# Tail of the expert stage and final layer norm: last expert pair's down product, PSUM accumulation of both output halves, and the conditional overflow path

A Trainium2 kernel in Tile, reviewed for correctness before it was run.

## The reference

~~~python
import jax, jax.numpy as jnp
from jax import lax
import numpy as np
D_MODEL = 1024
BATCH = 1
SEQ = 256
DEPTH = 1
A_HEADS = 8
A_HEAD_DIM = 64
IDX_HEADS = 8
IDX_DIM = 64
TOPK_MAX = 256
B_HEADS = 8
Q_LORA = 384
KV_LORA = 256
QK_NOPE = 64
QK_ROPE = 32
V_DIM = 64
ROPE_THETA = 10000.0
Q_BLOCK = 128
N_EXPERTS = 32
TOP_K = 4
D_FF = 1024
SWIGLU_LIMIT = 7.0
SWIGLU_ALPHA = 1.702
DN_ALPHA = (2 * DEPTH) ** 0.25
DN_BETA = (8 * DEPTH) ** -0.25
LN_EPS = 1e-5
RMS_EPS = 1e-6
A_WIDTH = A_HEADS * A_HEAD_DIM
B_WIDTH = B_HEADS * V_DIM
SPLITS = (A_WIDTH, A_WIDTH, A_WIDTH, IDX_HEADS * IDX_DIM, IDX_DIM, IDX_HEADS,
          Q_LORA, KV_LORA, QK_ROPE, 2 * D_MODEL)
D_IN = sum(SPLITS)
kernel_name = "hybrid_dsa_mla_gated_moe_deepnorm"
def layer_norm(x, g, b):
    xf = x.astype(jnp.float32)
    mu = jnp.mean(xf, axis=-1, keepdims=True)
    var = jnp.mean(jnp.square(xf - mu), axis=-1, keepdims=True)
    return ((xf - mu) * lax.rsqrt(var + LN_EPS) * g + b).astype(x.dtype)
def rms_norm(x, g):
    xf = x.astype(jnp.float32)
    return (xf * lax.rsqrt(jnp.mean(jnp.square(xf), -1, keepdims=True) + RMS_EPS) * g).astype(x.dtype)
def rope(x, positions):
    half = x.shape[-1] // 2
    inv_freq = ROPE_THETA ** (-jnp.arange(half, dtype=jnp.float32) / half)
    ang = positions.astype(jnp.float32)[..., None] * inv_freq
    ang = ang.reshape(ang.shape[:2] + (1,) * (x.ndim - 3) + (half,))
    cos, sin = jnp.cos(ang).astype(x.dtype), jnp.sin(ang).astype(x.dtype)
    x1, x2 = x[..., :half], x[..., half:]
    return jnp.concatenate([x1 * cos - x2 * sin, x1 * sin + x2 * cos], axis=-1)
def sweep_query_blocks(block_fn, seq):
    out = lax.map(block_fn, jnp.arange(seq // Q_BLOCK) * Q_BLOCK)
    out = jnp.moveaxis(out, 0, 1)
    return out.reshape((out.shape[0], seq) + out.shape[3:])
def dsa_attention(q, k, v, q_idx, k_idx, w_idx):
    seq = q.shape[1]
    k_sel = min(TOPK_MAX, seq // 4)
    key_pos = jnp.arange(seq)
    scale = A_HEAD_DIM ** -0.5
    idx_scale = IDX_DIM ** -0.5
    w_scale = IDX_HEADS ** -0.5
    def block(start):
        qb = lax.dynamic_slice_in_dim(q, start, Q_BLOCK, axis=1)
        qib = lax.dynamic_slice_in_dim(q_idx, start, Q_BLOCK, axis=1)
        wb = lax.dynamic_slice_in_dim(w_idx, start, Q_BLOCK, axis=1)
        q_pos = start + jnp.arange(Q_BLOCK)
        causal = key_pos[None, :] <= q_pos[:, None]
        rel = jax.nn.relu(jnp.einsum('bthd,bsd->bths', qib, k_idx).astype(jnp.float32) * idx_scale)
        score = jnp.einsum('bths,bth->bts', rel, wb.astype(jnp.float32) * w_scale)
        score = jnp.where(causal[None], score, -jnp.inf)
        _, sel = lax.top_k(score, k_sel)
        valid = sel <= q_pos[None, :, None]
        k_g = jax.vmap(lambda kb, ib: kb[ib])(k, sel)
        v_g = jax.vmap(lambda vb, ib: vb[ib])(v, sel)
        logits = jnp.einsum('bthd,btkhd->bhtk', qb, k_g).astype(jnp.float32) * scale
        logits = jnp.where(valid[:, None], logits, -jnp.inf)
        p = jax.nn.softmax(logits, axis=-1).astype(v.dtype)
        return jnp.einsum('bhtk,btkhd->bthd', p, v_g)
    return sweep_query_blocks(block, seq)
def mla_attention(q_nope, q_rope, k_nope, k_rope, v):
    seq = q_nope.shape[1]
    key_pos = jnp.arange(seq)
    scale = (QK_NOPE + QK_ROPE) ** -0.5
    def block(start):
        qn = lax.dynamic_slice_in_dim(q_nope, start, Q_BLOCK, axis=1)
        qr = lax.dynamic_slice_in_dim(q_rope, start, Q_BLOCK, axis=1)
        q_pos = start + jnp.arange(Q_BLOCK)
        causal = key_pos[None, :] <= q_pos[:, None]
        logits = (jnp.einsum('bthd,bshd->bhts', qn, k_nope)
                  + jnp.einsum('bthd,bsd->bhts', qr, k_rope)).astype(jnp.float32) * scale
        logits = jnp.where(causal[None, None], logits, -jnp.inf)
        p = jax.nn.softmax(logits, axis=-1).astype(v.dtype)
        return jnp.einsum('bhts,bshd->bthd', p, v)
    return sweep_query_blocks(block, seq)
def routed_experts(h, w_router, b_router, w_up, b_up, w_down, b_down):
    bsz, seq, d = h.shape
    t = h.reshape(-1, d)
    logits = (t @ w_router + b_router).astype(jnp.float32)
    top_vals, top_idx = lax.top_k(logits, TOP_K)
    gates = jax.nn.softmax(top_vals, axis=-1)
    combine = jnp.sum(jax.nn.one_hot(top_idx, N_EXPERTS, dtype=jnp.float32) * gates[..., None], axis=1)
    def expert(acc, p):
        wu, bu, wd, bd, c = p
        a = t @ wu + bu
        g = jnp.minimum(a[:, :D_FF], SWIGLU_LIMIT)
        lin = jnp.clip(a[:, D_FF:], -SWIGLU_LIMIT, SWIGLU_LIMIT)
        y = ((lin + 1.0) * (g * jax.nn.sigmoid(SWIGLU_ALPHA * g))) @ wd + bd
        return acc + c[:, None].astype(t.dtype) * y, None
    acc, _ = lax.scan(expert, jnp.zeros_like(t), (w_up, b_up, w_down, b_down, combine.T))
    return acc.reshape(bsz, seq, d)
def setup_inputs(seed: int = 0) -> dict:
    key = jax.random.key(seed)
    ks = jax.random.split(key, 24)
    f32 = jnp.float32
    L = DEPTH
    def nrm(k, shape, scale):
        return jax.random.normal(k, shape, f32) * scale
    x = nrm(ks[0], (BATCH, SEQ, D_MODEL), 1.0)
    start = jax.random.randint(ks[1], (BATCH, 1), 0, 4096, dtype=jnp.int32)
    positions = start + jnp.arange(SEQ, dtype=jnp.int32)[None, :]
    return {
        "x": x,
        "positions": positions,
        "w_in": nrm(ks[2], (L, D_MODEL, D_IN), D_MODEL ** -0.5),
        "b_gate": nrm(ks[3], (L, 2 * D_MODEL), 0.1),
        "rms_cq": 1.0 + nrm(ks[4], (L, Q_LORA), 0.01),
        "rms_ckv": 1.0 + nrm(ks[5], (L, KV_LORA), 0.01),
        "w_uq": nrm(ks[6], (L, Q_LORA, B_HEADS * (QK_NOPE + QK_ROPE)), Q_LORA ** -0.5),
        "w_ukv": nrm(ks[7], (L, KV_LORA, B_HEADS * (QK_NOPE + V_DIM)), KV_LORA ** -0.5),
        "w_o_a": nrm(ks[8], (L, A_WIDTH, D_MODEL), A_WIDTH ** -0.5),
        "w_o_b": nrm(ks[9], (L, B_WIDTH, D_MODEL), B_WIDTH ** -0.5),
        "w_out": nrm(ks[10], (L, D_MODEL, D_MODEL), D_MODEL ** -0.5 * DN_BETA),
        "ln1_g": 1.0 + nrm(ks[11], (L, D_MODEL), 0.01),
        "ln1_b": nrm(ks[12], (L, D_MODEL), 0.01),
        "w_router": nrm(ks[13], (L, D_MODEL, N_EXPERTS), D_MODEL ** -0.5),
        "b_router": nrm(ks[14], (L, N_EXPERTS), 0.01),
        "w_up": nrm(ks[15], (L, N_EXPERTS, D_MODEL, 2 * D_FF), D_MODEL ** -0.5),
        "b_up": nrm(ks[16], (L, N_EXPERTS, 2 * D_FF), 0.01),
        "w_down": nrm(ks[17], (L, N_EXPERTS, D_FF, D_MODEL), D_FF ** -0.5 * DN_BETA),
        "b_down": nrm(ks[18], (L, N_EXPERTS, D_MODEL), 0.01),
        "ln2_g": 1.0 + nrm(ks[19], (L, D_MODEL), 0.01),
        "ln2_b": nrm(ks[20], (L, D_MODEL), 0.01),
    }
def reference(x, positions, w_in, b_gate, rms_cq, rms_ckv, w_uq, w_ukv, w_o_a, w_o_b,
              w_out, ln1_g, ln1_b, w_router, b_router, w_up, b_up, w_down, b_down,
              ln2_g, ln2_b):
    bsz, seq, _ = x.shape
    offsets = [int(o) for o in np.cumsum(SPLITS)[:-1]]
    for l in range(DEPTH):
        z = x @ w_in[l]
        qa, ka, va, qi, ki, wi, cq, ckv, kr, gates = jnp.split(z, offsets, axis=-1)
        qa = rope(qa.reshape(bsz, seq, A_HEADS, A_HEAD_DIM), positions)
        ka = rope(ka.reshape(bsz, seq, A_HEADS, A_HEAD_DIM), positions)
        va = va.reshape(bsz, seq, A_HEADS, A_HEAD_DIM)
        qi = rope(qi.reshape(bsz, seq, IDX_HEADS, IDX_DIM), positions)
        ki = rope(ki, positions)
        o_a = dsa_attention(qa, ka, va, qi, ki, wi).reshape(bsz, seq, A_WIDTH)
        qb = (rms_norm(cq, rms_cq[l]) @ w_uq[l]).reshape(bsz, seq, B_HEADS, QK_NOPE + QK_ROPE)
        q_nope, q_rope = qb[..., :QK_NOPE], rope(qb[..., QK_NOPE:], positions)
        kv = (rms_norm(ckv, rms_ckv[l]) @ w_ukv[l]).reshape(bsz, seq, B_HEADS, QK_NOPE + V_DIM)
        k_nope, v_b = kv[..., :QK_NOPE], kv[..., QK_NOPE:]
        k_rope = rope(kr, positions)
        o_b = mla_attention(q_nope, q_rope, k_nope, k_rope, v_b).reshape(bsz, seq, B_WIDTH)
        g = jax.nn.sigmoid(gates + b_gate[l]).reshape(bsz, seq, 2, D_MODEL)
        mix = g[:, :, 0] * (o_a @ w_o_a[l]) + g[:, :, 1] * (o_b @ w_o_b[l])
        h = layer_norm(DN_ALPHA * x + mix @ w_out[l], ln1_g[l], ln1_b[l])
        ffn = routed_experts(h, w_router[l], b_router[l], w_up[l], b_up[l], w_down[l], b_down[l])
        x = layer_norm(DN_ALPHA * h + ffn, ln2_g[l], ln2_b[l])
    return x
_drawn_inputs = setup_inputs
def setup_inputs(seed=0):
    import zlib
    import numpy as np
    out = dict(_drawn_inputs(seed))
    spreads = {}
    factors = {'b_gate': 4.568,
     'rms_cq': 8.0,
     'rms_ckv': 8.0,
     'ln1_b': 2.691,
     'b_router': 3.155,
     'b_up': 8.0,
     'b_down': 8.0,
     'ln2_g': 5.675,
     'ln2_b': 5.898}
    for name, (base, spread) in spreads.items():
        noise = np.random.default_rng([zlib.crc32(name.encode()), seed]).standard_normal(out[name].shape)
        drawn = base * np.exp(spread * noise) if base else spread * noise
        out[name] = __import__('jax').numpy.asarray(drawn.astype(out[name].dtype))
    for name, factor in factors.items():
        out[name] = (out[name] * factor).astype(out[name].dtype)
    return out
~~~

## The kernel before

This version passed the check below.

Parts that the change does not touch are left out, as marked.

~~~python
import math
from contextlib import ExitStack, nullcontext
import concourse.bass as bass
import concourse.tile as tile
from concourse import mybir
from concourse.bass import ds
from concourse.masks import make_identity
from concourse._compat import with_exitstack
F32 = mybir.dt.float32
F32R = mybir.dt.float32r
BF16 = mybir.dt.bfloat16
EN = mybir.EngineType
I32 = mybir.dt.int32
AF = mybir.ActivationFunctionType
OP = mybir.AluOpType
AX = mybir.AxisListType
PSUM = bass.MemoryType.PSUM
P = 128
D = 1024
T = 256
NT = T // P
KD = D // P
AH, AD = 8, 64
NSEL = 64
BH, QL, KVL, NOPE, ROPE, VD = 8, 384, 256, 64, 32, 64
NE, TOPK, FF = 32, 4, 1024
CAP = 64
NR1, NSP = 7, 3
ALPHA = 2.0 ** 0.25
LN_EPS, RMS_EPS = 1e-5, 1e-6
LIMIT, SW = 7.0, 1.702
OQA, OKA, OVA, OQI, OKI, OWI, OCQ, OCKV, OKR, OG = (
    0, 512, 1024, 1536, 2048, 2112, 2120, 2504, 2760, 2792)
NEG = -3.0e38
BIG = 1.0e30
MAGIC = 12582912.0
# ... lines 37 to 39 left out
PI_IN = 3.1415925
HALF_PI = math.pi / 2
ORDER = """
# ... lines 43 to 47 left out
POOL = "1 4 5 10 14 15 17 18 19 21 22 29 36 38 40 41 43"
FLIP = 1
@with_exitstack
def decoder_layer(ctx: ExitStack, tc: tile.TileContext, A, dbg=None):
    nc = tc.nc
    te, ve, se, ge, sy = nc.tensor, nc.vector, nc.scalar, nc.gpsimd, nc.sync
    cst = ctx.enter_context(tc.tile_pool(name="cst", bufs=1))
    ring1 = tc.alloc_tile_pool(name="ring1", bufs=NR1)
    ps4 = ctx.enter_context(tc.tile_pool(name="ps4", bufs=2, space=PSUM))
    ps2 = ctx.enter_context(tc.tile_pool(name="ps2", bufs=2, space=PSUM))
    ps1 = ctx.enter_context(tc.tile_pool(name="ps1", bufs=2, space=PSUM))
    def pair():
        return ps4.tile([P, 2, 512], F32, name="pair")
    def bank():
        return ps2.tile([P, 512], F32, name="bank")
    def misc():
        return ps1.tile([P, 512], F32, name="misc")
    turn, seq, once = [0], [ring1], []
    def slot(dtype=F32):
# ... lines 67 to 70 left out
        return pool.tile([P, 2048], dtype, name="w")
    def slot2():
        turn[0] += 1
        return seq[(turn[0] - 1) % len(seq)].tile([P, 4096], F32, name="w2")
# ... lines 75 to 80 left out
    pre = tc.alloc_tile_pool(name="pre", bufs=1)
    src = tc.alloc_tile_pool(name="src", bufs=1)
    work = tc.alloc_tile_pool(name="work", bufs=2)
    att = tc.alloc_tile_pool(name="att", bufs=1)
    soon = tc.alloc_tile_pool(name="soon", bufs=1)
# ... lines 86 to 91 left out
    tmp1 = att.tile([P, 4, T], F32, name="tmp1", tag="v", bufs=2)
    tmp2 = att.tile([P, 4, T], F32, name="tmp2", tag="v", bufs=2)
    pos_i = tmp1[:, 0].bitcast(I32)
    cc = cst.tile([P, 5], F32, name="cc")
    sy.dma_start(cc, A["consts"])
    sy.dma_start(pos_i, A["positions"].to_broadcast([P, T]))
    vecs = cst.tile([21, P], F32, name="vecs")
# ... lines 99 to 108 left out
    xh = src.tile([P, KD, T], F32R, name="xh")
    xl = src.tile([P, KD, T], F32R, name="xl")
    flip, spare, aside = [0], [], [int(i) for i in POOL.split()]
    def part(w, a, k, to=None):
        if spare:
            hi, lo = spare[flip[0] % len(spare) if to is None else to]
        else:
            hi, lo = [att.tile([P, 1024], F32R, name=n, bufs=NSP) for n in ("wh", "wl")]
# ... lines 117 to 121 left out
        return [t.rearrange("p (k c) -> p k c", k=k) for t in (hi, lo)]
    def split(src, hi, lo):
        se.copy(hi, src)
        ve.tensor_sub(lo, src, hi.bitcast(F32))
# ... lines 126 to 132 left out
    ident = cst.tile([P, P], F32, name="ident")
    make_identity(nc, ident)
    ones = cst.tile([P, P], F32, name="ones")
    ve.memset(ones, 1.0)
    tri = cst.tile([P, 2, P], BF16, name="tri")
# ... lines 138 to 140 left out
    iota1 = cst.tile([P, P], F32, name="iota1")
    ge.iota(iota1, pattern=[[1, P]], base=1, channel_multiplier=0,
            allow_small_or_imprecise_dtypes=True)
    mhalf = cst.tile([P, 4], F32, name="mhalf")
    ve.memset(mhalf, -0.5)
    warm = cst.tile([P, 1], F32, name="warm")
# ... lines 147 to 154 left out
    vecT = cst.tile([P, 21], F32, name="vecT")
# ... lines 156 to 162 left out
    def rope(ps, n, tab, outs):
        xs = soon.tile([P, 2, T], F32, name="rxs", bufs=1)
        m = soon.tile([P, 2, T], F32, name="rm", bufs=1)
# ... lines 166 to 173 left out
    def rot():
        return soon.tile([P, 2, T], F32, name="rot", bufs=5)
# ... lines 176 to 182 left out
    kim = soon.tile([P, 1, T], F32, name="kim")
    kam = soon.tile([P, 4, T], F32, name="kam")
    kbm = soon.tile([P, 8, T], F32, name="kbm")
# ... lines 186 to 188 left out
    tr_ = soon.tile([P, 2, T], F32, name="tr_")
    trb = att.tile([P, 2, 2, T], F32, name="trb", tag="p1")
    kr_in = work.tile([P, 1, T], F32, name="kr_in", tag="sq")
    wi = soon.tile([P, NT, 8], F32, name="wi")
    mbias, cbias = [[soon.tile([P, (b + 1) * P], F32, name=f"{n}{b}") for b in range(NT)] for n in ("mbias", "cbias")]
    cq = att.tile([P, 10, T], F32R, name="cq", tag="p0")
    ch, cl = cq[:, 0:5], cq[:, 5:10]
    rs = soon.tile([P, NT, 2], F32, name="rs")
    qsc = soon.tile([P, NT, 2], F32, name="qsc")
    rsk = soon.tile([P, T], F32, name="rsk")
# ... lines 199 to 232 left out
    def rope_key():
        kr = work.tile([P, T], F32, name="kr", tag="sq")
# ... lines 235 to 239 left out
        wiT = work.tile([64, T], F32, name="wiT", tag="sq")
# ... lines 241 to 263 left out
    def index_scores(b, g):
        S = (b + 1) * P
        if g == 0:
            held["sc", b] = soon.tile([P, T], F32, name="sc", bufs=2)
        sc, qi = held["sc", b], held["qi", g]
        bg = scores(b, S, lambda r: qi[rows_of(r), r // 2], lambda r: kim[rows_of(r), 0])
        rel = work.tile([P, 4, T], F32, name="rel", tag="pr", bufs=4)
# ... lines 271 to 279 left out
    def selection(b):
        S = (b + 1) * P
# ... lines 282 to 284 left out
        for _ in range(NSEL // 8):
            m8 = work.tile([P, 8], F32, name="m8")
# ... lines 287 to 296 left out
    def latent(i):
# ... lines 298 to 303 left out
        sq = held["sq", i] = work.tile([P, T], F32, name="sq")
# ... lines 305 to 310 left out
    def latent_norms():
# ... lines 312 to 319 left out
        dg = held["dg"] = soon.tile([P, NT, P], F32, name="dg")
# ... lines 321 to 349 left out
    def value_b(b):
        if b == 0:
            held["vb"] = att.tile([P, NT, 512], F32, name="vb", tag="v", bufs=2)
# ... lines 353 to 357 left out
    def values_a():
        held["va"] = va = att.tile([P, NT, 512], F32, name="va", tag="v", bufs=2)
# ... lines 360 to 371 left out
    def softmax(name, b, q, k, bias, scale):
        S = (b + 1) * P
        bg = scores(b, S, q, k)
        pr = held[name] = work.tile([P, 4, T], F32, name="pr", bufs=4)
        st = work.tile([P, 4, 4], F32, name="st")
# ... lines 377 to 394 left out
    def turned(br, g, b):
        if g == b == 0:
            held["to", br] = [att.tile([P, 10, T], F32, name="pT0", tag="p0")[:, :8], att.tile([P, 8, P], F32, name="pT1", tag="p1"),
                              pre.tile([P, 4, T], F32R, name=br + "h"), pre.tile([P, 4, T], F32R, name=br + "l")]
# ... lines 399 to 415 left out
    def gates(j, a):
        if a == 0:
            held["g", j] = bank().rearrange("p (a t) -> p a t", a=2), pre.tile([P, 2, T], F32, name="gT", bufs=KD), load(16 + j + j // 2, 2)
# ... lines 419 to 453 left out
    per = ctx.enter_context(tc.tile_pool(name="per", bufs=1, reuse_waits="tile", side="right"))
    moe = ctx.enter_context(tc.tile_pool(name="moe", bufs=1, reuse_waits="tile", side="right"))
    ring2 = tc.alloc_tile_pool(name="ring2", bufs=1, reuse_waits="tile", side="right")
    xrows = tc.alloc_tile_pool(name="xrows", bufs=1, reuse_waits="tile", side="right")
# ... lines 458 to 460 left out
    spare.append(pieces(per.tile([P, 2, 1024], F32R, name="sh", tag="h")))
    lnv = per.tile([96, P], F32, name="lnv")
    for n in range(3):
        sy.dma_start(lnv[32 * n:32 * n + 32], A["norms"])
    br = per.tile([NE, 1], F32, name="br")
    sy.dma_start(br, A["b_router"].rearrange("(a b) -> a b", b=1))
    brd = per.tile([NE, NE], F32, name="brd")
    ve.tensor_scalar(brd, ident[:NE, :NE], br, None, op0=OP.mult)
    lnx = per.tile([P, 16], F32, name="lnx")
    sy.dma_start(lnx, A["ln1_up"])
    wr = per.tile([P, KD, NE], F32, name="wr", tag="wr")
# ... lines 472 to 476 left out
    def bias_parts(name, g, out, raw=None):
        if raw is None:
            raw = per.tile([96, 512], F32, name="braw")
# ... lines 480 to 491 left out
    bdn = per.tile([96, 2, 512], BF16, name="bdown")
    def next_bup(g, raw=None):
        bup[g] = per.tile([96, 512], BF16, name="bup", bufs=3)
        bias_parts("up", g, bup[g], raw)
    lnp = per.tile([96, P], BF16, name="lnp")
    pick = per.tile([96, 32], BF16, name="pick")
    for i in range(3):
        ve.tensor_copy(pick[32 * i:32 * i + 32], ident[32 * i:32 * i + 32, 32 * i:32 * i + 32])
    fold = per.tile([P, NE], F32, name="fold")
    for i in range(4):
        ve.tensor_copy(fold[32 * i:32 * i + 32], ident[32 * i:32 * i + 32, 32 * i:32 * i + 32])
    spare.append(pieces(moe.tile([P, 2, 1024], F32R, name="sy", tag="y")))
    spare.append(pieces(per.tile([P, 2, 1024], F32R, name="sacc", tag="acc")))
    def router_tables():
        pt = misc()
        te.transpose(pt[:, :32], lnv[:32], ident[:32, :32])
        lnT = per.tile([P, 32], F32, name="lnT")
# ... lines 509 to 511 left out
        wg = per.tile([P, KD, NE], F32, name="wg")
        ge.tensor_mul(wg, wr, lnT[:, 0:8, None].to_broadcast([P, KD, NE]))
        ge.tensor_mul(wr, wr, lnT[:, 8:16, None].to_broadcast([P, KD, NE]))
        part_sums = per.tile([P, 2, NE], F32, name="part_sums")
# ... lines 516 to 521 left out
        rt = per.tile([P, 2, NE], F32, name="rt")
        ve.tensor_scalar(rt[:, 0], pt[:, :NE], -1.0, None, op0=OP.mult)
        ve.tensor_copy(rt[:, 1], pt[:, NE:2 * NE])
        return wg, rt, lnT
    def half(c):
        return slice(512 * c, 512 * c + 512)
    uo = [pair() for _ in range(NT)]
# ... lines 529 to 540 left out
    for j in range(KD):
# ... lines 542 to 558 left out
        if j == 3:
            xr = xrows.tile([P, NT, D], F32, name="xr")
            for b in range(NT):
                sy.dma_start(xr[:, b, :], A["x"][b * P:(b + 1) * P, :])
        m = [moe.tile([P, T], F32R, name="m" + n, tag="pm" if n == "h" else "pgT", bufs=2) for n in "hl"]
        split(t[:, 0], *m)
        mixed_h[j % 2], mixed_l[j % 2] = m
        if j == 1:
            next_bup(0)
            raws = [moe.tile([96, 512], F32, name="raw", tag="xg", bufs=2) for _ in range(2)]
# ... lines 569 to 576 left out
    def bn(src, b, c):
        if c == 0:
            stats[b] = moe.tile([P, 2, 6], F32, name="bs", bufs=2)
        ve.bn_stats(out=stats[b][:, c], in_=src)
    def moments(b):
        mv = moe.tile([P, 2], F32, name="mv", bufs=2)
        ve.bn_aggr(out=mv, in_=stats[b])
        rstd = moe.tile([P, 1], F32, name="rstd", bufs=2)
        ve.tensor_scalar(rstd, mv[:, 1:2], LN_EPS, None, op0=OP.add)
        rsqrt(rstd, rstd)
        return mv[:, 0:1], rstd
    def center(dst, src, c, mean, gb):
        ve.scalar_tensor_tensor(dst, src, mean, gb(0, c), op0=OP.subtract, op1=OP.mult)
    def scale(dst, c, rstd, gb):
        ve.scalar_tensor_tensor(dst, dst, rstd, gb(1, c), op0=OP.mult, op1=OP.add)
    def shift_of(mean, rstd):
        shift = moe.tile([P, 1], F32, name="shift", bufs=2)
        ge.tensor_mul(shift, mean, rstd)
        ge.tensor_scalar(shift, shift, -1.0, None, op0=OP.mult)
        return shift
    def scale_shift_aside(dst, c, gb):
        ge.tensor_mul(dst, dst, gb(0, c))
        ge.tensor_add(dst, dst, gb(1, c))
    stats = [None] * NT
    h = per.tile([P, NT, D], F32, name="h")
    lgb = [misc() for _ in range(NT)]
    lgp = [t[:, T:T + NE] for t in lgb]
    uT = moe.tile([P, KD, T], F32, name="uT", tag="y")
    lg = per.tile([P, NT, NE + 4], F32, name="lg")
    ve.memset(lg[:, :, NE:], 3.0e38)
    msk = per.tile([P, NT, NE], BF16, name="msk")
    gate = per.tile([P, NT, NE], F32, name="gate")
# ... lines 609 to 619 left out
    def sum_logits(b):
        s4 = moe.tile([P, P], F32, name="s4", tag="pgT", bufs=2)
        se.copy(s4, lgb[b][:, :P])
        te.matmul(lgp[b], s4, fold, start=True, stop=True)
    def choose(b, mean, rstd):
        ve.scalar_tensor_tensor(lg[:, b, :NE], rt[:, 0], mean, lgp[b], op0=OP.mult, op1=OP.add)
        ve.scalar_tensor_tensor(lg[:, b, :NE], lg[:, b, :NE], rstd, rt[:, 1], op0=OP.mult, op1=OP.add)
        m8 = per.tile([P, 8], F32, name="m8", bufs=2)
        ve.max(out=m8, in_=lg[:, b])
        rep = moe.tile([P, NE + 4], F32, name="rep", bufs=2)
# ... lines 630 to 632 left out
    def gates_of(b, m8):
        sm = moe.tile([P, 4], F32, name="sm", bufs=2)
# ... lines 635 to 640 left out
    def select(e0):
        pm = moe.tile([P, NT, 2, CAP], F32, name="pm", bufs=2)
# ... lines 643 to 645 left out
        return pm
    def shift_scale(dst, src, k, act):
        if act:
            se.activation(dst, src, AF.Identity, bias=lnx[:, 8 + k:9 + k], scale=lnx[:, k:k + 1])
# ... lines 650 to 661 left out
    def gathered(pt, kk, act):
        xg = moe.tile([P, 4, P], F32, name="xg", bufs=2)
        for k4 in range(4):
            shift_scale(xg[:, k4], pt[:, k4], 4 * kk + k4, act(k4))
        return xg
    def put_bias(out, rows, n, stride):
        for i in range(2):
            m = n + stride * i
            te.matmul(out[64 * i:64 * i + 64], pick[:, m:m + 1].to_broadcast([96, CAP]), rows, start=True, stop=False)
    def bias_up(ea, up):
        for c in range(4):
            put_bias(up[c % 2][:, c // 2], bup[ea // 8], 4 * (ea % 8) + c, 4)
            yield
    slot1 = per.tile([P, NT, NE], F32, name="slot1")
    nblk_i = per.tile([P, NE + 1], I32, name="nblk_i")
    def count_blocks():
        pc = bank()[:, :NE]
        te.matmul(pc, tri[:, 1], msk[:, 0], start=True, stop=False)
        te.matmul(pc, tri[:, 1], msk[:, 1], start=False, stop=True)
        cnt = per.tile([P, NE], F32, name="cnt")
        ve.tensor_copy(cnt, pc)
        nblk = per.tile([P, NE + 1], F32, name="nblk")
        ve.tensor_scalar(nblk[:, :NE], cnt, 0.5, None, op0=OP.is_gt)
        for i in range(1, T // CAP):
            ve.scalar_tensor_tensor(nblk[:, :NE], cnt, CAP * i + 0.5, nblk[:, :NE], op0=OP.is_gt, op1=OP.add)
        ve.reduce_max(out=nblk[:, NE:NE + 1], in_=nblk[:, :NE], axis=AX.X)
        ve.tensor_copy(nblk_i, nblk)
    with tc.manual_schedule(engines={EN.PE, EN.DVE, EN.Activation}):
        hb = lambda b, c: h[:, b, half(c)]
        w_out(KD - 1, 0, w)
        for c in range(2):
# ... lines 693 to 698 left out
        for c in range(2):
            bn(hb(0, c), 0, c)
        st = [moments(0)]
        for c in range(2):
            logits(0, c)
        for c in range(2):
            transpose_u(1, c)
        for c in range(2):
            bn(hb(1, c), 1, c)
        st.append(moments(1))
        sum_logits(0)
        for c in range(2):
            logits(1, c)
        shift = [shift_of(*m) for m in st]
        keep = bank()
        def idle_work(n):
            for _ in range(n):
                te.matmul(keep, tri[:96, 1], bup[0], start=True, stop=True)
        def normalise(b, c):
            se.activation(hb(b, c), hb(b, c), AF.Identity, bias=shift[b], scale=st[b][1])
        up0 = [pair(), pair()]
        fill = bias_up(0, up0)
        next(fill)
        next(fill)
        sum_logits(1)
        idle_work(4)
        top = [choose(b, *st[b]) for b in range(NT)]
        normalise(0, 0)
        normalise(1, 0)
        pr = bank()
        te.matmul(pr[:, 0:NE], tri[:, 0], msk[:, 0], start=True, stop=True)
        te.matmul(pr[:, NE:2 * NE], tri[:, 1], msk[:, 0], start=True, stop=False)
        for _ in fill:
            pass
        idle_work(2)
        te.matmul(pr[:, NE:2 * NE], tri[:, 0], msk[:, 1], start=False, stop=True)
        idle_work(4)
        ve.scalar_tensor_tensor(slot1, pr[:, :2 * NE].rearrange("p (b e) -> p b e", b=NT), 1.0, msk,
                                op0=OP.add, op1=OP.mult)
        pm0 = select(0)
        xg0 = moe.tile([P, 4, P], F32, name="xg", bufs=2)
# ... lines 740 to 748 left out
    acc = per.tile([P, NT, D], F32, name="acc")
# ... lines 750 to 752 left out
    def home(name, side):
        return ctx.enter_context(tc.tile_pool(name=name, bufs=1, reuse_waits="tile", side=side))
# ... lines 755 to 757 left out
    rings(*((p, 1) for p in homes))
    def add_rows(b, c, ps):
        ve.tensor_add(acc[:, b, half(c)], acc[:, b, half(c)], ps)
    def sigmoid(up, c, y):
        se.activation(y[:, 1, half(c)], up[c][:, 0], AF.Sigmoid, scale=SW)
    def swiglu(up, c, y):
        li, sg = y[:, 0, half(c)], y[:, 1, half(c)]
        ve.tensor_scalar(li, up[c][:, 1], LIMIT + 1.0, 1.0 - LIMIT, op0=OP.min, op1=OP.max)
        ve.scalar_tensor_tensor(sg, up[c][:, 0], LIMIT, sg, op0=OP.min, op1=OP.mult)
        ve.scalar_tensor_tensor(li, sg, LIMIT / (1.0 + math.exp(-SW * LIMIT)), li, op0=OP.min, op1=OP.mult)
    def transpose_y(y, q, room):
        aT = y[:, 1].rearrange("p (j s) -> p j s", j=8)
        yv = y[:, 0].rearrange("s (a p i) -> s a i p", a=2, i=4)
        pt = room.rearrange("p (j s) -> p j s", j=4)
        for j in range(4):
            te.transpose(pt[:, j], yv[:, q, j, :], ident)
        se.copy(aT[:, 4 * q:4 * q + 4], pt)
        return aT
    def up_view(e):
        return A["w_up"][e].rearrange("(k p i) f -> p k (i f)", p=P, i=2)
    def down_view(e):
        return A["w_down"][e].rearrange("(a p i) f -> p a (i f)", p=P, i=4)
    def spread(v, c, ps, last=True):
        for a in range(4):
            j = 8 * v + 4 * c + a
            te.matmul(ps[:, a * P:(a + 1) * P], pick[:, j:j + 1].to_broadcast([96, P]), lnp,
                      start=(a == 0), stop=(last and a == 3))
        return ps
    def last_norm(at):
        for i in range(4):
            se.copy(at[:, i], spread(2 + i // 2, i % 2, misc()))
        return at
    def scaled_residual():
        for c in range(2):
            g = spread(0, c, misc())
            for b in range(NT):
                ve.scalar_tensor_tensor(acc[:, b, half(c)], h[:, b, half(c)], ALPHA, g, op0=OP.mult, op1=OP.mult)
    def halves_of(t):
        return t[:, :2048], t[:, 2048:]
# ... lines 797 to 803 left out
    parts_at = [acc.rearrange("p b d -> p (b d)"), moe.tile([P, 2048], F32, name="wy", tag="y")]
# ... lines 805 to 808 left out
    for n, (f, e, k) in enumerate(ahead + [(fetch_down, 0, 0), (fetch_down, 1, 0), (fetch_down, 0, 1)]):
# ... lines 810 to 812 left out
        if n == 2:
            bup[3] = per.tile([96, 512], BF16, name="bup3", tag="wr")
            bias_parts("up", 3, bup[3])
    early[fetch_up, 1, KD // 2 - 1] = parts_at
    def fetch(f, e, k):
        return early.pop((f, e, k)) if (f, e, k) in early else f(e, k, slot2())
    def parts(y, dn, gs, c):
        se.activation(y[:, 0, half(c)], dn[c], AF.Copy, scale=gs)
        ve.scalar_tensor_tensor(y[:, 1, half(c)], dn[c], gs, y[:, 0, half(c)].bitcast(F32),
                                op0=OP.mult, op1=OP.subtract)
    def parts_of(dn, gs):
        y = moe.tile([P, 2, FF], F32R, name="yp", tag="y")
        for c in range(2):
            parts(y, dn, gs, c)
        return y
    def scatter(out, b, c, pT, y, start, stop=True):
        for a in range(2):
            te.matmul(out, pT[:, b, :], y[:, a, half(c)], start=(start and a == 0), stop=(stop and a == 1))
    def slots_of(ea, pm):
        pT = moe.tile([P, NT, P], F32R, name="pgT", bufs=2)
        gs = moe.tile([P, 1], F32, name="gsl", bufs=2)
        pt = bank()
        for b in range(NT):
            te.transpose(pt[:, P * b:P * b + P], pm[:, b].rearrange("p e s -> p (e s)"), ident)
        for b in range(NT):
            te.matmul(pt[:, 2 * P:2 * P + 2], pm[:, b].rearrange("p e s -> p (e s)"), gate[:, b, ea:ea + 2],
                      start=(b == 0), stop=(b == NT - 1))
        se.copy(pT, pt[:, :2 * P].rearrange("p (b t) -> p b t", b=NT))
        for i in range(2):
            ve.tensor_copy(gs[64 * i:64 * i + 64], pt[64 * i:64 * i + 64, 2 * P + i:2 * P + i + 1])
        return pT, gs
    def add_scattered(ea, b, pT, y):
        for c in range(2):
            pa = misc()
            if ea == 0:
                spread(1, c, pa, last=False)
            scatter(pa, b, c, pT, y, ea > 0)
            add_rows(b, c, pa)
    order = tc.manual_schedule(engines={EN.PE, EN.DVE, EN.Activation})
    with order:
        pm, up, xg = pm0, up0, [xg0, None]
        before = None
        def up_products(up, ws, k):
            for c in range(4):
                for i in range(2):
                    te.matmul(up[c % 2][64 * i:64 * i + 64, c // 2], xg[k // 4][:, k % 4, 64 * i:64 * i + 64],
                              ws[i][:, 512 * c:512 * c + 512], start=False, stop=(k == KD - 1))
        def down_products(dn, aT, ws, a, cs=(0, 1), js=(0, 1)):
            for c in cs:
                for j in js:
                    for i in range(2):
                        te.matmul(dn[c][64 * i:64 * i + 64, :], aT[:, 2 * a + j, 64 * i:64 * i + 64],
                                  ws[i][:, D * j + 512 * c:D * j + 512 * c + 512], start=False, stop=(a == 3 and j == 1))
        def bias_down(ea, dn, c):
            put_bias(dn[c], bdn[:, ea // 16], 2 * (ea % 16) + c, 2)
        for ea in range(0, NE - 4, 2):
            for k in range(KD):
                if ea == 0 and k == 2:
                    xg[1] = gathered(gather(pm, 1), 1, lambda k4: k4 % 2 == 0)
                if k % 2 == 0:
                    ws = [fetch(fetch_up, ea + i, k // 2) for i in range(2)]
                up_products(up, [w[k % 2] for w in ws], k)
                if ea == 0 and k == 4:
                    count_blocks()
                if k in (1, 2) and before:
                    add_scattered(ea - 2, k - 1, *before)
                if k == 3:
                    next_pm = select(ea + 2)
                if k == 4:
                    pT, gs = slots_of(ea, pm)
            y = moe.tile([P, 2, FF], F32, name="y")
            for c in range(2):
                sigmoid(up, c, y)
            swiglu(up, 0, y)
            next_a = gather(next_pm, 0)
            dn = [bank(), bank()]
            aT = transpose_y(y, 0, misc())
            xg = [gathered(next_a, 0, lambda k4: True), None]
            swiglu(up, 1, y)
            for c in range(2):
                bias_down(ea, dn, c)
            for a in range(4):
                if a % 2 == 0:
                    ws = [fetch(fetch_down, ea + i, a // 2) for i in range(2)]
                down_products(dn, aT, [w[a % 2] for w in ws], a)
                if a == 0:
                    transpose_y(y, 1, misc())
                    xg[1] = gathered(gather(next_pm, 1), 1, lambda k4: False)
                    if ea == 0:
                        scaled_residual()
            y = parts_of(dn, gs)
            before = pT, y
            pm, up = next_pm, [pair(), pair()]
            for _ in bias_up(ea + 2, up):
                pass
        ea, eb = NE - 4, NE - 2
        kept = seq[turn[0] % len(seq):] + seq[:turn[0] % len(seq)]
        gb2, yb = halves_of(kept.pop(0).tile([P, 4096], F32, name="w2"))
        gb2, yb = gb2.rearrange("p (v n) -> p v n", v=4), yb.rearrange("p (a n) -> p a n", a=2)
        seq[:], turn[0] = kept, 0
        def fetch_halves(view, p, k, to, which=(0, 1)):
# ... lines 914 to 923 left out
        for k in range(KD // 2):
            fetch_halves(up_view, eb, k, wup)
        for p in (ea, eb):
            for a in range(2):
                fetch_halves(down_view, p, a, wdn, (0,) if (p, a) == (eb, 1) else (0, 1))
        for c, js in ((0, slice(0, 2)), (1, slice(0, 1)), (1, slice(1, 2))):
            for e in (eb, eb + 1):
                to, of = [t.rearrange("p (j f) -> p j f", j=2)[:, js, half(c)] for t in
                          (wdn[e, 1][1], halves_of(down_view(e)[:, 1])[1])]
                sy.dma_start(to, of)
        ups = lambda p, k: [wup[p + i, k // 2][k % 2] for i in range(2)]
        downs = lambda p, a: [wdn[p + i, a // 2][a % 2] for i in range(2)]
        for k in range(KD):
            up_products(up, ups(ea, k), k)
            if k in (1, 2):
                add_scattered(ea - 2, k - 1, *before)
            if k == 3:
                next_pm = select(eb)
            if k == 4:
                slots_a = slots_of(ea, pm)
            if k == 5:
                last_norm(gb2)
        y = moe.tile([P, 2, FF], F32, name="y")
        for c in range(2):
            sigmoid(up, c, y)
        swiglu(up, 0, y)
        next_a = gather(next_pm, 0)
        aT = transpose_y(y, 0, misc())
        xg = [gathered(next_a, 0, lambda k4: True), None]
        swiglu(up, 1, y)
        next_a = gather(next_pm, 1)
        up = [pair(), pair()]
        for _ in bias_up(eb, up):
            pass
        xg[1] = gathered(next_a, 1, lambda k4: False)
        for k in range(KD):
            up_products(up, ups(eb, k), k)
            if k == 0:
                transpose_y(y, 1, misc())
            if k == 4:
                slots_b = slots_of(eb, next_pm)
            if k == 5:
                second = [misc() for _ in range(NT)]
                for b in range(NT):
                    te.matmul(second[b], ident, acc[:, b, half(1)], start=True, stop=False)
        for c in range(2):
            sigmoid(up, c, yb)
            swiglu(up, c, yb)
        dn = [bank(), bank()]
        for c in range(2):
            bias_down(ea, dn, c)
        down_products(dn, aT, downs(ea, 0), 0)
        room = pair()
        aTb = transpose_y(yb, 0, room[:, 0])
        down_products(dn, aT, downs(ea, 1), 1)
        transpose_y(yb, 1, room[:, 1])
        for a in (2, 3):
            down_products(dn, aT, downs(ea, a), a)
        y = parts_of(dn, slots_a[1])
        dn = [pair()[:, 0], room[:, 0]]
        for c in range(2):
            bias_down(eb, dn, c)
        pT, gs = slots_b
        for a in range(3):
            down_products(dn, aTb, downs(eb, a), a)
            if a == 0:
                first = [bank() for _ in range(NT)]
                for b in range(NT):
                    scatter(first[b], b, 0, slots_a[0], y, True, False)
                    scatter(second[b], b, 1, slots_a[0], y, False, False)
        yp = moe.tile([P, 2, FF], F32R, name="yp", tag="y")
        down_products(dn, aTb, downs(eb, 3), 3, (0,))
        parts(yp, dn, gs, 0)
        down_products(dn, aTb, downs(eb, 3), 3, (1,), (0,))
        for b in range(NT):
            scatter(first[b], b, 0, pT, yp, False)
            add_rows(b, 0, first[b])
            bn(acc[:, b, half(0)], b, 0)
        down_products(dn, aTb, downs(eb, 3), 3, (1,), (1,))
        quarters = [slice(512 + 256 * q, 768 + 256 * q) for q in range(2)]
        for q in range(2):
            se.activation(yp[:, 0, quarters[q]], dn[1][:, 256 * q:256 * q + 256], AF.Copy, scale=gs)
            ve.scalar_tensor_tensor(yp[:, 1, quarters[q]], dn[1][:, 256 * q:256 * q + 256], gs,
                                    yp[:, 0, quarters[q]].bitcast(F32), op0=OP.mult, op1=OP.subtract)
        for q, a in ((0, 0), (1, 0), (0, 1), (1, 1)):
            for b in range(NT):
                te.matmul(second[b][:, 256 * q:256 * q + 256], pT[:, b, :], yp[:, a, quarters[q]],
                          start=False, stop=(q == a == 1))
    def final(src, at):
        gb = lambda i, c: at[:, 2 * i + c]
        rows = slot2()[:, :2048].rearrange("p (b d) -> p b d", b=NT)
        dst = lambda b, c: rows[:, b, half(c)]
        bn(src(0, 1), 0, 1)
        st = [moments(0)]
        bn(src(1, 1), 1, 1)
        shift = shift_of(*st[0])
        se.activation(dst(0, 1), src(0, 1), AF.Identity, bias=shift, scale=st[0][1])
        scale_shift_aside(dst(0, 1), 1, gb)
        st.append(moments(1))
        center(dst(0, 0), src(0, 0), 0, st[0][0], gb)
        scale(dst(0, 0), 0, st[0][1], gb)
        for c in range(2):
            center(dst(1, c), src(1, c), c, st[1][0], gb)
            scale(dst(1, c), c, st[1][1], gb)
        for b, c in ((0, 0), (1, 0), (0, 1), (1, 1)):
            sy.dma_start(A["out"][b * P:(b + 1) * P, half(c)], dst(b, c))
    with tc.manual_schedule(engines={EN.PE, EN.DVE, EN.Activation}):
        final(lambda b, c: second[b] if c else acc[:, b, half(0)], gb2)
        for b in range(NT):
            se.copy(acc[:, b, half(1)], second[b])
    def more(e, base):
        sl = moe.tile([P, NT], F32, name="sl")
        gt = moe.tile([P, NT], F32, name="gt")
        ve.tensor_copy(sl, slot1[:, :, ds(e, 1)].rearrange("p b o -> p (b o)"))
        ve.tensor_copy(gt, gate[:, :, ds(e, 1)].rearrange("p b o -> p (b o)"))
        bu = slot2()[0:1, :2048]
        sy.dma_start(bu, A["b_up"][ds(e, 1), :])
        bd = slot2()[0:1, :D]
        sy.dma_start(bd, A["b_down"][ds(e, 1), :])
        ve.tensor_scalar(sl, sl, float(base), None, op0=OP.subtract)
        ve.tensor_scalar(bu[:, D:], bu[:, D:], 1.0, None, op0=OP.add)
        pm, pg = [moe.tile([P, NT, P], F32, name=n, tag="pm", bufs=2) for n in ("pm", "pg")]
        for b in range(NT):
            ve.tensor_scalar(pm[:, b], iota1, sl[:, b:b + 1], None, op0=OP.is_equal)
            ve.tensor_scalar(pg[:, b], pm[:, b], gt[:, b:b + 1], None, op0=OP.mult)
        xgs = []
        for kk in range(KD // 4):
            xg = moe.tile([P, 4, P], F32, name="xg", bufs=2)
            xgs.append(xg)
            pt = misc().rearrange("p (k s) -> p k s", k=4)
            for k4 in range(4):
                k = 4 * kk + k4
                for b in range(NT):
                    te.matmul(pt[:, k4], columns(b, k), pm[:, b], start=(b == 0), stop=(b == NT - 1))
            for k4 in range(4):
                shift_scale(xg[:, k4], pt[:, k4], 4 * kk + k4, k4 % 2 == 0)
        pt = misc().rearrange("p (b t) -> p b t", b=4)
        for b in range(NT):
            te.transpose(pt[:, b], pg[:, b], ident)
        pgT = moe.tile([P, NT, P], F32, name="pgT", bufs=2)
        se.copy(pgT, pt[:, :NT])
        up = [pair(), pair()]
        for c in range(4):
            te.matmul(up[c % 2][:, c // 2], ones[0:1, :], bu[:, 512 * c:512 * c + 512], start=True, stop=False)
        for k in range(KD):
            if k % 2 == 0:
# ... lines 1070 to 1072 left out
            for c in range(4):
                te.matmul(up[c % 2][:, c // 2], xgs[k // 4][:, k % 4], t[:, 512 * c:512 * c + 512], start=False, stop=(k == KD - 1))
        y = moe.tile([P, 2, FF], F32, name="y")
        for c in range(2):
            sigmoid(up, c, y)
            swiglu(up, c, y)
        for q in range(2):
            aT = transpose_y(y, q, misc())
        dn = [bank(), bank()]
        for c in range(2):
            te.matmul(dn[c], ones[0:1, :], bd[:, 512 * c:512 * c + 512], start=True, stop=False)
        for a in range(4):
            if a % 2 == 0:
                t2 = slot2()
                sy.dma_start(t2, w_dn_rows[ds(e * 2 + a // 2, 1)].rearrange("a p f -> p (a f)"))
            t = halves_of(t2)[a % 2]
            for j in range(2):
                for c in range(2):
                    te.matmul(dn[c], aT[:, 2 * a + j], t[:, D * j + 512 * c:D * j + 512 * c + 512],
                              start=False, stop=(a == 3 and j == 1))
        for c in range(2):
            se.copy(y[:, 0, 512 * c:512 * c + 512], dn[c])
        for b in range(NT):
            for c in range(2):
                pa = misc()
                te.matmul(pa, pgT[:, b, :], y[:, 0, 512 * c:512 * c + 512], start=True, stop=True)
                add_rows(b, c, pa)
    w_up_rows = A["w_up"].rearrange("e (k p i) f -> (e k) p (i f)", p=P, i=2)
    w_dn_rows = A["w_down"].rearrange("e (a p i) f -> (e a) p (i f)", p=P, i=4)
    most = nc.values_load(nblk_i[0:1, NE:NE + 1], min_val=0, max_val=T // CAP)
    with tc.If(most > 1):
        with tc.For_i(0, NE, 1) as e:
            blocks = nc.values_load(nblk_i[0:1, ds(e, 1)], min_val=0, max_val=T // CAP)
            with tc.If(blocks > 1):
                more(e, CAP)
            with tc.If(blocks > 3):
                more(e, 3 * CAP)
        at = slot2()[:, :2048].rearrange("p (v n) -> p v n", v=4)
        for b in range(NT):
            bn(acc[:, b, half(0)], b, 0)
        final(lambda b, c: acc[:, b, half(c)], last_norm(at))
_INS = ["x", "positions", "b_gate", "rms_cq", "rms_ckv", "ln1_g", "ln1_b", "w_router", "b_router",
        "w_up", "b_up", "w_down", "b_down", "ln2_g", "ln2_b"]
def _pack(inputs):
    import numpy as np
    w_in, w_uq, w_ukv = (np.asarray(inputs[n])[0] for n in ("w_in", "w_uq", "w_ukv"))
    def rows(w):
        return w.reshape(w.shape[0] // P, P, -1).transpose(1, 0, 2)
    def flat(*parts):
        b = np.concatenate([a.reshape(P, -1) for a in parts], axis=1)
        out = np.zeros((P, 2048), b.dtype)
        out[:, :b.shape[1]] = b
        return out
    r = lambda a, n: list(range(a, a + n))
    wi, uq, ukv = rows(w_in), rows(w_uq), rows(w_ukv)
    oa, ob, out = (rows(np.asarray(inputs[n])[0]) for n in ("w_o_a", "w_o_b", "w_out"))
    mixed = [c for a in range(2) for half in range(2) for c in r(32 * half + 16 * a, 16)]
    def two(base, c):
        return wi[:, :, [base + 64 * h + d for h in (2 * c, 2 * c + 1) for d in mixed]]
    def pair(base, g):
        return flat(two(base, 2 * g), two(base, 2 * g + 1))
    w8 = np.zeros((P, KD, P), wi.dtype)
# ... lines 1135 to 1137 left out
    blocks = [flat(wi[:, :, 2 * [OKI + d for d in mixed]], w8)]
    blocks += [pair(OQI, g) for g in range(2)]
    lat = [wi[:, :, OCQ + P * i:OCQ + P * i + P] for i in range(5)]
    blocks += [flat(*lat[2 * i:2 * i + 2]) for i in range(3)]
# ... lines 1142 to 1149 left out
    for g in range(2):
        blocks += [pair(OQA, g), pair(OKA, g)]
    blocks += [flat(wi[:, 4 * i:4 * i + 4, OVA:OVA + 512]) for i in range(2)]
    for m in range(4):
# ... lines 1154 to 1158 left out
def _layout(inputs):
    import numpy as np
    arrays = {}
    for name in _INS:
        a = np.ascontiguousarray(inputs[name])
        arrays[name] = a if name == "positions" else a.reshape(a.shape[1:])
    arrays["norms"] = np.stack([arrays.pop(n) for n in ("ln1_g", "ln1_b", "ln2_g", "ln2_b")]).reshape(32, P)
    ln1 = np.stack([np.asarray(inputs[n]).reshape(KD // 2, P, 2) for n in ("ln1_g", "ln1_b")])
# ... lines 1167 to 1179 left out
def kernel(**inputs):
    import concourse.bacc as bacc
    from concourse.bass_utils import run_bass_kernel_spmd
    nc = bacc.Bacc("TRN2", target_bir_lowering=False, num_devices=1)
    arrays = _layout(inputs)
    A = {n: nc.dram_tensor(n, a.shape, mybir.dt.from_np(a.dtype), kind="ExternalInput").ap()
         for n, a in arrays.items()}
    A["out"] = nc.dram_tensor("out", (T, D), F32, kind="ExternalOutput").ap()
    with tile.TileContext(nc, schedule_with_timeline_sim=True) as tc:
        decoder_layer(tc, A)
    r = run_bass_kernel_spmd(nc, [arrays], core_ids=[0])
    return r.results[0]["out"].reshape(1, T, D)
~~~

## The change

The change shortens the serial tail after the last pair of experts. Both halves of the residual-plus-experts sum now accumulate in PSUM (`first` and `second`, each seeded by an identity matmul of `acc`), so the vector adds into `acc` leave the critical path. The last down product is cut into one 512-column span and two 256-column spans in separate banks, so scaling and splitting can start on each span separately. The final norm moves one scale-and-shift to the PE, as a diagonal matmul on top of a preloaded `ln2_b`, and the copies back to `acc` run only when an expert overflows its 64 slots.

~~~diff
--- before.py
+++ after.py
@@ -976,62 +976,83 @@
         room = pair()
         aTb = transpose_y(yb, 0, room[:, 0])
         down_products(dn, aT, downs(ea, 1), 1)
         transpose_y(yb, 1, room[:, 1])
-        for a in (2, 3):
-            down_products(dn, aT, downs(ea, a), a)
+        sums = pair()
+        first = [sums[:, b] for b in range(NT)]
+        down_products(dn, aT, downs(ea, 2), 2)
+        for b in range(NT):
+            te.matmul(first[b], ident, acc[:, b, half(0)], start=True, stop=False)
+        down_products(dn, aT, downs(ea, 3), 3)
         y = parts_of(dn, slots_a[1])
-        dn = [pair()[:, 0], room[:, 0]]
-        for c in range(2):
-            bias_down(eb, dn, c)
+        spans = [slice(0, 512), slice(512, 768), slice(768, 1024)]
+        dn = [room[:, 0]] + [bank()[:, :256] for _ in range(2)]
+        def begin(n):
+            for i in range(2):
+                m = 2 * (eb % 16) + 2 * i + (n > 0)
+                rows = bdn[:, eb // 16, spans[n].start % 512:(spans[n].stop - 1) % 512 + 1]
+                te.matmul(dn[n][64 * i:64 * i + 64], pick[:, m:m + 1].to_broadcast([96, CAP]), rows,
+                          start=True, stop=False)
+        def last_products(a, ns=range(3), js=(0, 1)):
+            ws = downs(eb, a)
+            for n in ns:
+                if a == 0:
+                    begin(n)
+                for j in js:
+                    for i in range(2):
+                        te.matmul(dn[n][64 * i:64 * i + 64], aTb[:, 2 * a + j, 64 * i:64 * i + 64],
+                                  ws[i][:, D * j + spans[n].start:D * j + spans[n].stop], start=False,
+                                  stop=(a == 3 and j == 1))
         pT, gs = slots_b
-        for a in range(3):
-            down_products(dn, aTb, downs(eb, a), a)
-            if a == 0:
-                first = [bank() for _ in range(NT)]
-                for b in range(NT):
-                    scatter(first[b], b, 0, slots_a[0], y, True, False)
-                    scatter(second[b], b, 1, slots_a[0], y, False, False)
+        last_products(0)
+        for c in range(2):
+            for b in range(NT):
+                scatter((first, second)[c][b], b, c, slots_a[0], y, False, False)
+        last_products(1)
+        last_products(2)
         yp = moe.tile([P, 2, FF], F32R, name="yp", tag="y")
-        down_products(dn, aTb, downs(eb, 3), 3, (0,))
-        parts(yp, dn, gs, 0)
-        down_products(dn, aTb, downs(eb, 3), 3, (1,), (0,))
+        def split_rows(n):
+            at = spans[n]
+            se.activation(yp[:, 0, at], dn[n], AF.Copy, scale=gs)
+            ve.scalar_tensor_tensor(yp[:, 1, at], dn[n], gs, yp[:, 0, at].bitcast(F32), op0=OP.mult, op1=OP.subtract)
+        last_products(3, (0,))
+        split_rows(0)
+        last_products(3, (1, 2), (0,))
+        last_products(3, (1, 2), (1,))
+        for n in (1, 2):
+            split_rows(n)
         for b in range(NT):
             scatter(first[b], b, 0, pT, yp, False)
-            add_rows(b, 0, first[b])
-            bn(acc[:, b, half(0)], b, 0)
-        down_products(dn, aTb, downs(eb, 3), 3, (1,), (1,))
-        quarters = [slice(512 + 256 * q, 768 + 256 * q) for q in range(2)]
-        for q in range(2):
-            se.activation(yp[:, 0, quarters[q]], dn[1][:, 256 * q:256 * q + 256], AF.Copy, scale=gs)
-            ve.scalar_tensor_tensor(yp[:, 1, quarters[q]], dn[1][:, 256 * q:256 * q + 256], gs,
-                                    yp[:, 0, quarters[q]].bitcast(F32), op0=OP.mult, op1=OP.subtract)
-        for q, a in ((0, 0), (1, 0), (0, 1), (1, 1)):
+        for b in range(NT):
+            bn(first[b], b, 0)
+        for n, a in ((1, 0), (2, 0), (1, 1), (2, 1)):
             for b in range(NT):
-                te.matmul(second[b][:, 256 * q:256 * q + 256], pT[:, b, :], yp[:, a, quarters[q]],
-                          start=False, stop=(q == a == 1))
-    def final(src, at):
+                te.matmul(second[b][:, 256 * n - 256:256 * n], pT[:, b, :], yp[:, a, spans[n]],
+                          start=False, stop=(n == 2 and a == 1))
+    def final(src, at, ps):
         gb = lambda i, c: at[:, 2 * i + c]
         rows = slot2()[:, :2048].rearrange("p (b d) -> p b d", b=NT)
         dst = lambda b, c: rows[:, b, half(c)]
+        spread(3, 1, ps, last=False)
         bn(src(0, 1), 0, 1)
         st = [moments(0)]
         bn(src(1, 1), 1, 1)
         shift = shift_of(*st[0])
-        se.activation(dst(0, 1), src(0, 1), AF.Identity, bias=shift, scale=st[0][1])
-        scale_shift_aside(dst(0, 1), 1, gb)
+        se.activation(dst(0, 0), src(0, 0), AF.Identity, bias=shift, scale=st[0][1])
+        scale_shift_aside(dst(0, 0), 0, gb)
         st.append(moments(1))
-        center(dst(0, 0), src(0, 0), 0, st[0][0], gb)
-        scale(dst(0, 0), 0, st[0][1], gb)
+        center(dst(0, 1), src(0, 1), 1, st[0][0], gb)
+        dg = moe.tile([P, P], F32, name="dg", tag="pgT", bufs=2)
+        ve.tensor_scalar(dg, ident, st[0][1], None, op0=OP.mult)
+        te.matmul(ps, dg, dst(0, 1), start=False, stop=True)
         for c in range(2):
             center(dst(1, c), src(1, c), c, st[1][0], gb)
             scale(dst(1, c), c, st[1][1], gb)
-        for b, c in ((0, 0), (1, 0), (0, 1), (1, 1)):
+        se.copy(dst(0, 1), ps)
+        for b, c in ((1, 0), (0, 1), (0, 0), (1, 1)):
             sy.dma_start(A["out"][b * P:(b + 1) * P, half(c)], dst(b, c))
     with tc.manual_schedule(engines={EN.PE, EN.DVE, EN.Activation}):
-        final(lambda b, c: second[b] if c else acc[:, b, half(0)], gb2)
-        for b in range(NT):
-            se.copy(acc[:, b, half(1)], second[b])
+        final(lambda b, c: (first, second)[c][b], gb2, room[:, 1])
     def more(e, base):
         sl = moe.tile([P, NT], F32, name="sl")
         gt = moe.tile([P, NT], F32, name="gt")
         ve.tensor_copy(sl, slot1[:, :, ds(e, 1)].rearrange("p b o -> p (b o)"))
@@ -1100,8 +1121,11 @@
     w_up_rows = A["w_up"].rearrange("e (k p i) f -> (e k) p (i f)", p=P, i=2)
     w_dn_rows = A["w_down"].rearrange("e (a p i) f -> (e a) p (i f)", p=P, i=4)
     most = nc.values_load(nblk_i[0:1, NE:NE + 1], min_val=0, max_val=T // CAP)
     with tc.If(most > 1):
+        for b in range(NT):
+            se.copy(acc[:, b, half(0)], first[b])
+            se.copy(acc[:, b, half(1)], second[b])
         with tc.For_i(0, NE, 1) as e:
             blocks = nc.values_load(nblk_i[0:1, ds(e, 1)], min_val=0, max_val=T // CAP)
             with tc.If(blocks > 1):
                 more(e, CAP)
@@ -1109,9 +1133,9 @@
                 more(e, 3 * CAP)
         at = slot2()[:, :2048].rearrange("p (v n) -> p v n", v=4)
         for b in range(NT):
             bn(acc[:, b, half(0)], b, 0)
-        final(lambda b, c: acc[:, b, half(c)], last_norm(at))
+        final(lambda b, c: acc[:, b, half(c)], last_norm(at), misc())
 _INS = ["x", "positions", "b_gate", "rms_cq", "rms_ckv", "ln1_g", "ln1_b", "w_router", "b_router",
         "w_up", "b_up", "w_down", "b_down", "ln2_g", "ln2_b"]
 def _pack(inputs):
     import numpy as np
~~~

## The check

The check is the build for the chip, then a run in the instruction-level simulator with its race detector on. The run must end, and the outputs must be finite and agree with the reference within bounds. The ways it can end:

A. it passes
B. a data race: two accesses to the same memory (SBUF, PSUM or DRAM) that nothing orders, a PSUM bank conflict among them
C. a semaphore race: a wait that different increments can meet, or an increment or clear that is not ordered with a wait and can change what the wait sees
D. deadlock or hang: instructions wait on each other for ever, whether the build finds the cycle, the simulator stops, or the run times out
E. NaN or inf turns up in an output or on the way
F. wrong values: finite, but they differ from the reference by more than the check allows
G. a read of memory that was never written or still holds another tile's data, or an access out of bounds
H. the build refuses the kernel: no space, an operand or instruction that the hardware rules do not allow, or a check of the builder such as low-precision accumulation
I. the chip stops the program with an error

## The review, before the run

**PSUM slots.** There are two `pair`, two `bank` and two `misc` slots, eight banks in all.
- `second` holds both `misc` slots from k == 5.
- `room` takes the slot of `up[0]`, and `sums = pair()` takes that of `up[1]`. The last reader of `up[1]` is `swiglu(up, 1, yb)`. The second `transpose_y` on `yb` already needs that result, and it precedes the first write of `first` in PE order.
- The new `bank()[:, :256]` pair follows the old `dn` pair, whose last readers are in `parts_of`. `begin(1)` and `begin(2)` therefore wait on ACT and DVE work that needs only earlier PE work. No cycle.
- `dn[0] = room[:, 0]` and `ps = room[:, 1]` are written after the ACT copies of the two transposes, and they are separate banks.

**Accumulation bits.** The Trainium skill's PSUM page says a start clears the bits of the whole bank on the quadrants written.
- Each `dn[n]` has its own bank. `begin` starts partitions 0–63 and then 64–127, which are disjoint quadrants.
- `first[0]` and `first[1]` are the two banks of `sums`, each started once by the identity matmul. All scatters into them use `start=False`.
- `spread(3, 1, ps, last=False)` starts only at a == 0, and the next three column blocks overwrite on clear bits. The `dg` matmul then adds over all 512 columns. `add_scattered` already uses this pattern.

**Indices.** In `begin`, m = 2·14 + 2i + (n > 0), so 28 to 31. This equals the old `put_bias` index with c = n > 0. Row slices are 0:512, 0:256 and 256:512. Weight columns `D * j + spans[n].start` tile the old 512-column ranges exactly. `second[b][:, 256 * n - 256:256 * n]` gives 0:256 and 256:512. `spread(3, 1)` picks rows 28–31 of `norms`, the second half of `ln2_b`.

**SBUF reuse.** `yp` shares tag `y` with the previous parts, whose scatters are all emitted before its first write. `dg` under tag `pgT` (two slots) replaces `slots_a[0]`, last read by those scatters. `se.copy(dst(0, 1), ps)` overwrites an operand of the `dg` matmul, but it also reads that matmul's output.

**Engine order.** DVE runs the splits, then `bn(first[b])`, `bn(second[0])`, the moments, `center` and `dg`. PE needs only the splits and, last, `dg` and `dst(0, 1)`. ACT waits on `shift`, and then on that matmul. No cycle in the manual order.

**Numerics.** `acc` passes through an fp32 identity, as `second` already did. The result is (x − mean)·g·rstd + b in fp32. With about 32 tokens per expert and a capacity of 64, `most > 1` is unlikely to be taken on drawn data.

**Least trusted place.** The copies now sit under `with tc.If(most > 1):` and are the last readers of `first` and `second`. Both tiles are allocated outside.
- Until those copies, `second` owns both `misc` slots and `sums` owns one of two `pair` slots.
- Inside the same If, `more` asks for `misc()` several times and for `up = [pair(), pair()]`, and `last_norm(at)` asks for `misc()` again.
- If the release of an outer tile is placed in the If after its copies, the slots free up and everything fits.
- If the release is placed in the allocating block, after the If as a unit, then 0 of 2 `misc` and 1 of 2 `pair` slots are free. The build would then find a slot deadlock even though the branch is never run.
- The earlier version freed `second` before the If, so it gives no precedent. Nothing in the code settles this point.

The rest closes. The copies come first in the branch and a release follows from a tile's accessors, so building is judged slightly more likely than not.

A 0.52, B 0.04, C 0.01, D 0.32, E 0.01, F 0.03, G 0.02, H 0.04, I 0.01

Forecast: A

## The result

The version deadlocked.

~~~text
DeadlockException: Deadlock detected!
Tile misc_6445 (needed by I-6401, BassTileLoopBlock from kernel.py::1128) is waiting for a slot of tag 'misc' (without tag= or offset=, a tile's tag is its name) of pool 'ps1' (bufs=2); all of that tag's slots are held by misc_6170, misc_6171.
If the tiles on a line above must be live at the same time, raise bufs= for their tag or give some of them another tag.
  line 1212, in kernel: with tile.TileContext(nc, schedule_with_timeline_sim=True) as tc:
~~~

## The repair

A later version passed the same check. Against the failing version:

~~~diff
--- before.py
+++ after.py
@@ -1046,18 +1046,21 @@
         te.matmul(ps, dg, dst(0, 1), start=False, stop=True)
         for c in range(2):
             center(dst(1, c), src(1, c), c, st[1][0], gb)
             scale(dst(1, c), c, st[1][1], gb)
         se.copy(dst(0, 1), ps)
         for b, c in ((1, 0), (0, 1), (0, 0), (1, 1)):
             sy.dma_start(A["out"][b * P:(b + 1) * P, half(c)], dst(b, c))
     with tc.manual_schedule(engines={EN.PE, EN.DVE, EN.Activation}):
         final(lambda b, c: (first, second)[c][b], gb2, room[:, 1])
+        for b in range(NT):
+            for c in range(2):
+                se.copy(acc[:, b, half(c)], (first, second)[c][b])
     def more(e, base):
         sl = moe.tile([P, NT], F32, name="sl")
         gt = moe.tile([P, NT], F32, name="gt")
         ve.tensor_copy(sl, slot1[:, :, ds(e, 1)].rearrange("p b o -> p (b o)"))
         ve.tensor_copy(gt, gate[:, :, ds(e, 1)].rearrange("p b o -> p (b o)"))
         bu = slot2()[0:1, :2048]
         sy.dma_start(bu, A["b_up"][ds(e, 1), :])
         bd = slot2()[0:1, :D]
         sy.dma_start(bd, A["b_down"][ds(e, 1), :])
@@ -1116,21 +1119,18 @@
         for b in range(NT):
             for c in range(2):
                 pa = misc()
                 te.matmul(pa, pgT[:, b, :], y[:, 0, 512 * c:512 * c + 512], start=True, stop=True)
                 add_rows(b, c, pa)
     w_up_rows = A["w_up"].rearrange("e (k p i) f -> (e k) p (i f)", p=P, i=2)
     w_dn_rows = A["w_down"].rearrange("e (a p i) f -> (e a) p (i f)", p=P, i=4)
     most = nc.values_load(nblk_i[0:1, NE:NE + 1], min_val=0, max_val=T // CAP)
     with tc.If(most > 1):
-        for b in range(NT):
-            se.copy(acc[:, b, half(0)], first[b])
-            se.copy(acc[:, b, half(1)], second[b])
         with tc.For_i(0, NE, 1) as e:
             blocks = nc.values_load(nblk_i[0:1, ds(e, 1)], min_val=0, max_val=T // CAP)
             with tc.If(blocks > 1):
                 more(e, CAP)
             with tc.If(blocks > 3):
                 more(e, 3 * CAP)
         at = slot2()[:, :2048].rearrange("p (v n) -> p v n", v=4)
         for b in range(NT):
             bn(acc[:, b, half(0)], b, 0)
~~~

## Which parts matter

Each of these was run through the same check:

- only the part of the repair at lines 1055 to 1055 (from `def more(e, base):`) of the failing version: deadlocked, as before
- only the part of the repair at lines 1125 to 1127 (from `for b in range(NT):`) of the failing version: passed the check

## Why

The cause is where the copies back to `acc` were put. The change moved those of `second` out of the straight-line code and into the conditional branch, and put new ones of `first` beside them:

`with tc.If(most > 1):`
`se.copy(acc[:, b, half(0)], first[b])`
`se.copy(acc[:, b, half(1)], second[b])`

`first` (two views of `sums`) and `second` lie in PSUM tiles allocated outside that branch. From the numbering of the repair, the copies are lines 1125 to 1127 of the failing version. The line after them, 1128, is `with tc.For_i(0, NE, 1) as e:`, the loop block named in the message.

In code order the holder comes first. `second = [misc() for _ in range(NT)]` takes both slots of `misc` in the last up product. No later line asks for `misc()` until the branch, so the two held tiles, misc_6170 and misc_6171, are `second[0]` and `second[1]`. Next come the copies at the head of the branch, and then the loop, whose body `more` asks for `misc()` again. That later request, misc_6445, is the waiter.

The loop needs a `misc` slot, and both slots wait for the release of `second`. That release depends on every reader of `second`, the copies in the branch among them. Had it been placed just after those copies, the loop would have had its `misc` slots. It was not, and the reading that fits is that the release of a tile from outside waits for the whole If, which is scheduled as one unit. The If cannot finish before its loop is placed, the loop cannot be placed before the release, and the release comes after the If.

The message suggests raising `bufs=`, but there is no room. Two `pair` tiles of two banks, two `bank` and two `misc` make 2·2 + 2 + 2 = 8 banks, which is all of PSUM.

The part runs decide between the two halves of the repair:
- Adding the copies before `def more(e, base):` while keeping those in the branch still deadlocked. A read inside the If is therefore enough, whatever is copied earlier.
- Deleting lines 1125 to 1127 alone passed. The deletion is what breaks the cycle.

The deletion alone only satisfies this check. The products of the last two pairs, experts 28 to 31, are scattered into `first` and `second` and never added to `acc`. The overflow branch would then start from an `acc` without them, and its second `final` would overwrite `out` with wrong rows. That this run passed fits a branch not taken on the drawn inputs, though no run shows it directly.

The inserted copies restore those sums. They stand before the If, so the tiles are released before the branch needs their slots. The two halves together are a cure, at the price of four ScalarE copies on every run. The rest of the change (the three spans, the identity seed of `first`, the diagonal matmul in `final`) has no part in the fault, since the repair leaves it alone and passes.

The evidence does not settle whether `sums`, which holds one of two `pair` slots while `more` asks for two, would have blocked next: the message stops at `misc`. Nor does it show the scheduler's exact rule for where a release goes.

## On a chip

The fault would do no harm on a chip, because the build stops over tile slots before any program exists; this rests on the tool message. Shipping only the deletion would be different: by the code, an input with more than 64 tokens on one expert would get rows without the products of the last four experts' first 64 slots (not run).

## The review in hindsight

The review named the right place as its least trusted one and counted it correctly: "0 of 2 `misc` and 1 of 2 `pair` slots are free". It still forecast A, with 0.32 on D.

The step that went wrong is "The copies come first in the branch and a release follows from a tile's accessors, so building is judged slightly more likely than not." It assumed that the release of an outer tile may be placed inside the If right after its last reader. The dependence on the last reader says only the earliest point of a release, not the block that holds it.

The review called the point unsettled and said, correctly, that the old placement gives "no precedent". That placement was still a useful warning. The version that passed read `second` for the last time before the If, so both `misc` slots were free when the branch began. The change gave that up in a PSUM with no spare bank. With an If scheduled as one unit and zero free `misc` slots at its entry, D should have been the forecast.

## What to carry to other kernels

When a change moves the last read of a pooled tile into a conditional block, count the free slots of its tag at the block's entry as if the tile stayed held to the block's end. If the block, or a loop in it, asks for that tag again and no slot is left, expect a slot deadlock when the kernel is built, even if the branch is never taken. Copy such tiles to their long-lived home before the block and leave no read of them inside it; here the early copies alone, with the reads still in the branch, deadlocked as before. When a fix deletes lines in a branch the check may not take, confirm that the branch still gets its inputs, because a pass may not test it.
